# A change to a kernel

A Trainium2 kernel in raw Bass. Each change is traced through the code before it is run; then its result is given, and at the end why.

## The inputs

From the reference program:

~~~python
D_MODEL = 1024
BATCH = 1
SEQ = 256
DEPTH = 1
DN_HEADS = 4
DN_HEAD_DIM = 128
DN_WIDTH = DN_HEADS * DN_HEAD_DIM
DN_CONV = 4
DN_CHUNK = 64
MB_HEADS = 8
MB_HEAD_DIM = 64
MB_WIDTH = MB_HEADS * MB_HEAD_DIM
MB_BLOCK = 256
MB_TOPK = 3
MB_QCHUNK = 32
N_BRANCH = 2
IN_COLS = 4 * DN_WIDTH + 2 * DN_HEADS + 4 * MB_WIDTH + N_BRANCH * D_MODEL
NORM_EPS = 1e-6
LRU_W = 256
LRU_BLOCKS = 4
LRU_BLOCK_W = LRU_W // LRU_BLOCKS
LRU_C = 8.0
CONV_W = 4
MLSTM_HEADS = 4
MLSTM_HEAD_DIM = 64
MLSTM_W = MLSTM_HEADS * MLSTM_HEAD_DIM
MLSTM_CHUNK = 64
SB_HEADS = 4
SB_HEAD_DIM = 64
SB_W = SB_HEADS * SB_HEAD_DIM
SB_BLOCK = 128
FF = ((8 * D_MODEL // 3 + 255) // 256) * 256
EPS = 1e-6
SPLIT_SIZES = (LRU_W, LRU_W, 2 * MLSTM_W, MLSTM_W, MLSTM_W, MLSTM_HEADS, MLSTM_HEADS,
               SB_W, SB_W, SB_W, D_MODEL, D_MODEL, D_MODEL)
IN_COLS_2 = sum(SPLIT_SIZES)
GRID_W = 64
N_MEM = 256
HEAD_DIM = 64
NA_HEADS = 6
NA_WIDTH = NA_HEADS * HEAD_DIM
NA_WIN_ROWS = 8
NA_WIN_COLS = 16
def setup_inputs(seed=0):
    out = dict(first_inputs(seed))
    for name, value in second_inputs(seed + 1).items():
        if name != "x":
            out[name + "_2"] = value
    for name, value in third_inputs(seed + 2).items():
        if name != "x":
            out[name + "_3"] = value
    return out
def setup_inputs(seed=0):
    import zlib
    import numpy as np
    out = dict(_drawn_inputs(seed))
    spreads = {}
    factors = {'g_pre': 3.109,
     'g_post': 3.6,
     'dn_norm_g': 3.835,
     'norm_mix_g_2': 2.998,
     'lru_ba_2': 8.0,
     'lru_bx_2': 8.0,
     'mlstm_ig_b_2': 31.297,
     'norm_mix_g_3': 3.825,
     'norm_mem_g_3': 26.001,
     'na_rpb_3': 35.48,
     'rw_mu_w_3': 33.098,
     'rw_w2_3': 8.598,
     'rw_a0_3': 3.324,
     'rw_k_k_3': 43.4,
     'rw_k_a_3': 4.801,
     'rw_ln_g_3': 45.096,
     'rw_ln_b_3': 43.984,
     'norm_ffn_g_3': 23.167,
     'norm_final_g_3': 8.112,
     'norm_ffn_g_2': 5.696}
    for name, (base, spread) in spreads.items():
        noise = np.random.default_rng([zlib.crc32(name.encode()), seed]).standard_normal(out[name].shape)
        drawn = base * np.exp(spread * noise) if base else spread * noise
        out[name] = jnp.asarray(drawn.astype(out[name].dtype))
    for name, factor in factors.items():
        out[name] = (out[name] * factor).astype(out[name].dtype)
    return out
~~~

## The kernel

This version passes the check below. Parts that the changes do not touch are left out, as marked.

~~~python
from collections import Counter
from contextlib import ExitStack
import concourse.bass as bass
from concourse import mybir
import numpy as np
F32 = mybir.dt.float32
ALU = mybir.AluOpType
ACT = mybir.ActivationFunctionType
AX_X = mybir.AxisListType.X
P = 128
S = 256
TT = S // P
D = 1024
DC = D // P
BANK = 512
TILE = 512
# ... lines 17 to 34 left out
EXP, CAP, EFF = 16, 2 * S // 16, 2 * D
# ... lines 36 to 97 left out
class Chain:
    def __init__(self, engine, sem):
        self.engine, self.sem, self.n = engine, sem, 0
# ... lines 101 to 104 left out
class Chip:
    def __init__(self, nc, ctx, ins):
        self.nc, self.ins = nc, ins
        def sb(name, *shape):
            return ctx.enter_context(nc.sbuf_tensor(name, [P, *shape], F32))
# ... lines 110 to 118 left out
        self.hT = sb("hT", DC, S)
# ... lines 120 to 127 left out
        self.ps = ctx.enter_context(nc.psum_tensor("ps", [P, 8, BANK], F32))
        def sem(name):
            return ctx.enter_context(nc.semaphore(name))
# ... lines 131 to 136 left out
        self.psum_free = [sem(f"psum_free{u}") for u in range(2)]
        self.tiles = [0] * RING
        self.copied = [0] * 2
# ... lines 140 to 144 left out
        self.loads = sem("loads")
# ... lines 146 to 153 left out
        self.earlier = dict(self.stages)
        return self.block
    def wait_finished(self, engine, *names):
        for name in names:
            if self.earlier[name]:
                engine.wait_ge(self.finished[name], self.earlier[name])
# ... lines 160 to 183 left out
class Scratch:
    def __init__(self, k, first_slot=2):
        self.k, self.at, self.end = k, first_slot * SLOT, RING * SLOT
# ... lines 187 to 196 left out
    for slot, before, dst, src in loads:
        sp.wait_ge(k.tile_done[slot], before + 1)
        sp.dma_start(dst, src).then_inc(k.w_landed[slot], 16)
def each_tile(engine, n, first_slot, body, skip=0):
    if n // 2 > skip // 2:
        with engine.Fori(skip // 2, n // 2) as i:
            for u in range(2):
                body(i, u, (first_slot + u) % 2)
    if n % 2 and skip < n:
        body(n // 2, 0, first_slot)
class Stream:
    def __init__(self, k, parts, chunks=DC):
        self.k, self.parts, self.chunks = k, parts, chunks
        for part in parts:
            n = part["tiles"]
            first = k.next_slot
            part["first_slot"] = first
            part["start"], part["copied"] = list(k.tiles), list(k.copied)
            for slot, m in ((first, (n + 1) // 2), (1 - first, n // 2)):
                k.tiles[slot] += m
                k.copied[slot] += m
            k.next_slot = (first + n) % 2
        early = 2
        for part in parts:
            part["skip"] = min(early, part["tiles"])
            assert part["skip"] in (0, 2, part["tiles"])
            early -= part["skip"]
# ... lines 224 to 226 left out
    def ahead(self):
        loads = []
        for part in self.parts:
            for n in range(part["skip"]):
                slot = (part["first_slot"] + n) % 2
                loads.append((slot, part["start"][slot] + n // 2, *self.tile(part, n, slot)))
        return loads
def project(k, hT, stream, narrow=None, vector=None, between=None, sync=None, gpsimd=None, ahead=()):
# ... lines 235 to 247 left out
    def _(sp):
# ... lines 249 to 251 left out
        for n, part in enumerate(stream.parts):
# ... lines 253 to 257 left out
            each_tile(sp, part["tiles"], part["first_slot"], load, skip=part["skip"])
        issue(k, sp, ahead)
    @block.tensor
    def _(pe):
        k.wait_finished(pe, "vector", "scalar", "gpsimd")
        for index, part in enumerate(stream.parts):
            if narrow and index == 1:
                w, out, n, landed = narrow
                pe.wait_ge(k.late_landed, landed)
                for t in range(TT):
                    for c in range(chunks):
                        last = nc.tensor.matmul(k.ps[:, 4, t * n:(t + 1) * n], hT[:, c, t * P:(t + 1) * P], w[:, c, :],
# ... lines 270 to 273 left out
            src = part.get("src", hT)
            def multiply(i, u, slot):
                wt = k.ring[:, slot * SLOT:(slot + 1) * SLOT].rearrange("p (c n) -> p c n", n=TILE)
                pe.wait_ge(k.w_landed[slot], i * 16 + 16 * (part["start"][slot] + 1))
                pe.wait_ge(k.psum_free[slot], i + (part["copied"][slot] + 1))
# ... lines 279 to 290 left out
            each_tile(pe, part["tiles"], part["first_slot"], multiply)
# ... lines 292 to 294 left out
    def _(act):
        k.wait_finished(act, "tensor", "vector", "gpsimd")
        for index, part in enumerate(stream.parts):
# ... lines 298 to 302 left out
            def copy(i, u, slot):
# ... lines 304 to 307 left out
                last.then_inc(k.psum_free[slot], 1)
            each_tile(act, part["tiles"], part["first_slot"], copy)
# ... lines 310 to 324 left out
def wait_copied(k, dve, part):
    first, n = part["first_slot"], part["tiles"]
    for slot, m in ((first, (n + 1) // 2), (1 - first, n // 2)):
        if m:
            dve.wait_ge(k.psum_free[slot], part["copied"][slot] + 1 + m)
# ... lines 330 to 347 left out
def tok_part(k, w, col, width, tiles, rows, at, func=ACT.Copy):
    return {"w": columns(w, col, width), "width": width, "tiles": tiles, "channel_major": False,
            "out": to_tok(k, rows, at, width), "func": func}
def gate_part(k, w, col, tiles, gate, chunk=0):
    def out(n, b):
        return gate[:, bass.ds(n * (TILE // P) + (chunk + 2 * b), 2), :]
    return {"w": columns(w, col, TILE), "width": TILE, "tiles": tiles, "channel_major": True, "out": out, "func": ACT.Sigmoid}
class Merge:
    STEPS = {"branch_read": 12, "branch_done": 10, "merged": 4, "out_done": 3, "stats_ready": 2, "added": 4, "normed": 2, "turned": 4, "hT_act": 2, "hT_dve": 2}
    def __init__(self, k, name, branches, w_out, slots=(0, 1, 2, 3, 4), earlier=None, order=None):
        self.order = order or [(p, b) for p in range(DC // 2) for b in range(len(branches))]
        self.branches, self.loads, self.out = branches, [], []
        for n, br in enumerate(branches):
            slot = slots[n]
            at = slot * SLOT + br.get("at", 0)
            br["weights"] = k.ring[:, at:at + br["chunks"] * D].rearrange("p (c n) -> p c n", n=D)
            br["slot"], br["before"] = slot, None if "landed" in br else k.claim(slot)
            self.loads.append((slot, br["before"], br["weights"], br["w"].rearrange("(c p) n -> p c n", p=P)))
        for half in range(2):
            slot = slots[len(branches) + half]
            before = k.claim(slot)
            self.out.append((slot, before))
            self.loads.append((slot, before, k.slot(slot, D), w_out[half * TILE:(half + 1) * TILE, :].rearrange("(c p) n -> p c n", p=P)))
        self.rows = k.xs
        self.mixed = k.xn[:, :, :].rearrange("p t n -> p (t n)").rearrange("p (c s) -> p c s", s=S)
        self.before = self.STEPS if earlier else Counter()
        m = earlier
        self.branch_done, self.branch_read, self.merged, self.out_done = \
            (m.branch_done, m.branch_read, m.merged, m.out_done) if m else [k.sem(f"{name}_{what}") for what in ("branch_done", "branch_read", "merged", "out_done")]
        self.stats_ready, self.added, self.normed = (m.stats_ready, m.added, m.normed) if m else [k.sem(f"{name}_{what}") for what in ("stats_ready", "added", "normed")]
        self.turned, self.hT_act, self.hT_dve = (m.turned, m.hT_act, m.hT_dve) if m else [k.sem(f"{name}_{what}") for what in ("turned", "hT_act", "hT_dve")]
# ... lines 379 to 406 left out
def merge_branches(k, dve, m):
    nc = k.nc
    done = 0
    for i, (p, b) in enumerate(m.order):
        br = m.branches[b]
        pair = slice(2 * p, 2 * p + 2)
# ... lines 413 to 418 left out
        gate = br["gate"][:, pair, :]
        if b == 0:
            nc.vector.tensor_tensor(m.mixed[:, pair, :], sums, gate, ALU.mult).then_inc(m.branch_read, 1)
            continue
        nc.vector.tensor_tensor(gate, sums, gate, ALU.mult).then_inc(m.branch_read, 1)
        dve.wait_ge(m.branch_read, m.before["branch_read"] + i + 1)
        add = nc.vector.tensor_tensor(m.mixed[:, pair, :], m.mixed[:, pair, :], gate, ALU.add)
# ... lines 426 to 429 left out
def output_product(k, pe, m, t, h, c):
    if (t, h) == (0, 0) and c % 2 == 0:
        pe.wait_ge(m.merged, m.before["merged"] + c // 2 + 1)
    slot, before = m.out[c // 4]
    if (t, h) == (0, 0) and c % 4 == 0:
        pe.wait_ge(k.w_landed[slot], 16 * (before + 1))
    product = k.nc.tensor.matmul(k.ps[:, 4 + 2 * t + h, :], m.mixed[:, c, t * P:(t + 1) * P], k.slot(slot, D)[:, c % 4, h * BANK:(h + 1) * BANK],
                                 start=c == 0, stop=c == DC - 1)
    if (t, h) == (1, 1) and c % 4 == 3:
        product.then_inc(k.tile_done[slot], 1)
    elif c == DC - 1:
        product.then_inc(m.out_done, 1)
# ... lines 442 to 447 left out
def turned_scalar(k, act, m, t, gain):
    act.wait_ge(m.turned, m.before["turned"] + 2 * t + 1)
    for c in range(DC // 2):
        last = k.nc.scalar.activation(k.hT[:, c, t * P:(t + 1) * P], k.ps[:, 4 + 2 * t, c * P:(c + 1) * P], ACT.Copy, scale=gain(c))
    last.then_inc(m.hT_act, 1)
def turned_vector(k, dve, m, t, gain):
    dve.wait_ge(m.turned, m.before["turned"] + 2 * t + 2)
    for c in range(DC // 2, DC):
        last = k.nc.vector.tensor_scalar(k.hT[:, c, t * P:(t + 1) * P], k.ps[:, 5 + 2 * t, (c - DC // 2) * P:(c - DC // 2 + 1) * P], gain(c), None, ALU.mult)
    last.then_inc(m.hT_dve, 1)
class MergeStats:
    def __init__(self, k):
        self.sums, self.half, self.root, self.rstd = [k.stat[:, 8 * n:8 * n + 8] for n in range(4)]
# ... lines 461 to 464 left out
def first_merge(k, m, tiles, ahead):
    nc = k.nc
    st = MergeStats(k)
    gate, gain = k.tok[:, 1536:1536 + D], k.tok[:, 2560:2560 + D]
    junk = m.branches[1]["gate"][:, :, :].rearrange("p c s -> p (c s)").rearrange("p (t n) -> p t n", t=TT)
# ... lines 470 to 477 left out
    def _(sp):
        k.wait_finished(sp, "tensor", "vector", "scalar", "gpsimd")
        sp.dma_start(gate, k.ins["b_ada"][:, 2 * D:3 * D].partition_broadcast(P).rearrange("p a n -> p (a n)")).then_inc(gain_landed, 16)
# ... lines 481 to 486 left out
    def _(pe):
# ... lines 488 to 502 left out
        def project_rows(tile, bank, t, chunks):
            for c in chunks:
                last = nc.tensor.matmul(k.ps[:, bank, 0:tile["width"]], k.hT[:, c, t * P:(t + 1) * P], k.slot(tile["slot"], TILE)[:, c, 0:tile["width"]],
# ... lines 506 to 522 left out
    def _(dve):
# ... lines 524 to 526 left out
        k.vchain(nc.vector.tensor_tensor(gate, gate, k.ps[:, 4:6, :].rearrange("p b n -> p (b n)"), ALU.add))
        nc.vector.tensor_tensor(gain, gain, gate, ALU.mult).then_inc(row_read, 1)
# ... lines 529 to 543 left out
    def _(act):
# ... lines 545 to 568 left out
        for t in range(TT):
# ... lines 570 to 579 left out
            nc.scalar.activation(rows[:, t, S:2 * S], k.ps[:, 2 * t + 1, 0:S], ACT.Sigmoid)
# ... lines 581 to 599 left out
def convolve(k, dve, first, chunks, weights, dst):
    nc = k.nc
    for tap in range(4):
        for c in range(chunks):
            src = k.chan[:, first + c, PAD - 3 + tap:PAD - 3 + tap + S]
            if tap == 0:
                last = nc.vector.tensor_scalar(dst[:, c, 0:S], src, weights(tap, c), None, ALU.mult)
            else:
                last = nc.vector.scalar_tensor_tensor(out=dst[:, c, 0:S], in0=src, scalar=weights(tap, c),
                                                      in1=dst[:, c, 0:S], op0=ALU.mult, op1=ALU.add)
# ... lines 610 to 617 stand in the diff
            slot = k.next_slot
            k.next_slot = 1 - slot
# ... lines 620 to 626 stand in the diff
            w = k.slot(slot, TILE)
            for n in range(TILE // P):
                unit = 2 * i + n // 2
# ... lines 630 to 636 stand in the diff
                    elif c == DC - 1 and n == 3:
                        product.then_inc(k.tile_done[slot], 1)
                    yield
    def copy(self, k, act, unit):
        slot, before, gate = self.tiles[unit // 2]
        if unit % 2 == 0:
            act.wait_ge(self.done, unit // 2 + 1)
# ... lines 644 to 650 stand in the diff
    def diagonal(bank, at, lhs, rhs, g):
        for m in range(4):
            for q in (low, high):
                last = nc.tensor.matmul(k.ps[q, bank, at + m * 64:at + (m + 1) * 64], lhs[q, 4 * g + m, :], rhs[q, 4 * g + m, :], start=True, stop=True)
        return last
    for n in range(1, 6):
        before = 4 * (n - 1)
        for g in range(2):
            if n > 1:
                pe.wait_ge(k.inverse_updates, before - 2 + g + 1)
# ... lines 661 to 667 left out
    before = 4 * 5
# ... lines 669 to 684 left out
    def sums(bank, at=0):
        return k.ps[:, bank, at:at + 256].rearrange("p (m n) -> p m n", m=4)
    for n in range(1, 6):
        before = 4 * (n - 1)
# ... lines 689 to 695 left out
    before = 4 * 5
# ... lines 697 to 705 left out
def matrices(ap):
    def f(n, m=None):
        a = ap[:, n * P:(n + (m or 1)) * P]
        return a if m is None else a.rearrange("p (m n) -> p m n", m=m)
# ... lines 710 to 740 left out
def head(k, x, ahead):
# ... lines 742 to 808 left out
    def _(act):
        k.wait_finished(act, "tensor", "vector", "gpsimd")
        for u in range(2):
            act.sem_inc(k.psum_free[u], 1)
# ... lines 813 to 828 left out
        for c in (2, 3, 6, 7):
            act.wait_ge(k.products, X_TURNED + c // 2 + 1)
            act.wait_ge(k.vectors, MOD[c // 4])
            nc.scalar.activation(k.hT[:, c, :], chunk(c), ACT.Identity, bias=shift(c), scale=scale(c))
        k.finish(act, "scalar")
    @block.vector
    def _(dve):
# ... lines 836 to 841 left out
        for half in range(2):
# ... lines 843 to 854 left out
            for c in (4 * half, 4 * half + 1):
                dve.wait_ge(k.products, X_TURNED + c // 2 + 1)
                nc.vector.tensor_scalar(k.hT[:, c, :], chunk(c), scale(c), shift(c), ALU.mult, ALU.add)
        k.finish(dve, "vector")
    k.advance(pools=1, products=DC // 2 + 3, vectors=1 + TT + 4, activations=2 + MOD_TILES // 2)
class FirstScratch(Scratch):
    def __init__(self, k):
        super().__init__(k)
        n8 = 8 * P
        self.qkv = self.take(12 * S).rearrange("p (c s) -> p c s", s=S)
        self.norms = self.take(8 * S)
        self.tok = self.take(2 * TT * 512)
        self.k_tok, self.v_tok = [self.tok[:, n * n8:(n + 1) * n8].rearrange("p (m n) -> p m n", m=8) for n in range(2)]
        self.A_at = self.take(2 * n8)
        self.A, self.A_t = matrices(self.A_at[:, 0:n8]), matrices(self.A_at[:, n8:2 * n8])
        self.U, self.X, self.Y, self.qk, self.u_new = [matrices(self.take(n8)) for _ in range(5)]
        self.vb, self.kb = matrices(self.norms[:, 0:n8]), matrices(self.norms[:, n8:2 * n8])
        self.kd = matrices(self.take(4 * P))
        self.gain = self.take(P)
        self.beta, self.g, self.g_neg, self.G, self.eG, self.eGr, self.t1, self.t2 = [k.stat[:, 8 * n:8 * n + 8] for n in range(8)]
        self.ea, self.G_neg = k.stat[:, 64:68], k.stat[:, 72:80]
def delta_inputs(k, s, parts):
# ... lines 877 to 947 left out
    def softplus_and_beta(act):
# ... lines 949 to 952 left out
        nc.scalar.activation(th(s.beta), k.small[:, :, 0:4], ACT.Sigmoid).then_inc(k.activations, 1)
# ... lines 954 to 1027 left out
def delta_and_attention(k, s, fill, qT, kT, v, scale, mask, gate, out, yT, ahead):
# ... lines 1029 to 1062 left out
    turned, copied, mixed, finished = [k.sem(f"moba_{what}") for what in ("turned", "copied", "mixed", "finished")]
    y_turned, zeroed = k.sem("first_y_turned"), k.sem("delta_zeroed")
    block = k.next_stage()
    @block.sync
    def _(sp):
        k.wait_finished(sp, "tensor", "vector", "scalar", "gpsimd")
        issue(k, sp, fill.loads[2:])
        issue(k, sp, ahead)
    @block.gpsimd
    def _(pool):
        k.wait_finished(pool, "tensor", "vector", "scalar")
        nc.gpsimd.memset(Y(0, 8)[high, :, 0:64], 0.0).then_inc(zeroed, 1)
# ... lines 1075 to 1085 stand in the diff
        spend(10)
        pe.wait_ge(triangles, 1)
        invert_tensor(k, pe, spend, d_t, a21_t, d_x, d_y, d_u)
        spend(3)
        pe.wait_ge(whole_done, 2)
        pe.wait_ge(zeroed, 1)
        for n in range(8):
            nc.tensor.matmul(k.ps[:, 4 + n // 4, (n % 4) * P:(n % 4 + 1) * P], Y(n), vb(n), start=True, stop=True)
            if n == 3:
                for h in range(4):
                    last = nc.tensor.matmul(k.ps[:, 6, h * P:(h + 1) * P], kb(4 + h), Y(4 + h), start=True, stop=True)
# ... lines 1097 to 1142 left out
        def mix(u):
            pe.wait_ge(copied, u + 1)
# ... lines 1145 to 1186 left out
    def _(dve):
# ... lines 1188 to 1228 left out
        def finish(u):
# ... lines 1230 to 1232 left out
            nc.vector.tensor_tensor(by_parity(y_mb, u), by_parity(y_mb, u), by_parity(gate, u), ALU.mult).then_inc(finished, 1)
# ... lines 1234 to 1258 left out
    def _(act):
# ... lines 1260 to 1263 left out
        def copy(u):
# ... lines 1265 to 1267 left out
            nc.scalar.copy(probs_t[u], k.ps[:, b:b + n // BANK, :].rearrange("p b n -> p (b n)")).then_inc(copied, 1)
# ... lines 1269 to 1292 left out
def first_layer(k, x):
# ... lines 1294 to 1304 left out
    fill = GateFill(k, "first_gates", [(w[0, :, 4104 + n * TILE:4104 + (n + 1) * TILE], k.gates(2, n // 2)[:, n % 2 * 4:n % 2 * 4 + 4, :]) for n in range(4)])
    s = FirstScratch(k)
    beside, counts = delta_inputs(k, s, (*stream.parts[0:3], stream.parts[5]))
    project(k, k.hT, stream, narrow=(k.narrow_w[:, 0:64].rearrange("p (c n) -> p c n", n=8), k.small[:, :, 0:8], 8, 16 * LATE), ahead=fill.loads[0:2], **beside)
    k.advance(**counts)
    m = Merge(k, "first", [
        {"rows": lambda c: k.chan[:, c, PAD:PAD + S], "w": k.ins["w_proj_dn"][0], "chunks": 4, "gate": k.gates(2, 0)},
        {"rows": lambda c: k.chan[:, 4 + c, PAD:PAD + S], "w": k.ins["w_proj_mb"][0], "chunks": 4, "gate": k.gates(2, 1)},
# ... lines 1313 to 1318 left out
    tiles = second_layer_first_tiles(k)
# ... lines 1320 to 1327 left out
class SecondScratch(Scratch):
    def __init__(self, k):
        super().__init__(k, first_slot=3)
        self.qk = self.take(4 * S).rearrange("p (c s) -> p c s", s=S)
        self.xa = self.take(2 * S).rearrange("p (c s) -> p c s", s=S)
        self.gates_w = self.take(2 * 2 * P).rearrange("p (w c n) -> p w c n", w=2, c=2)
        self.lru = [self.take(2 * S).rearrange("p (c s) -> p c s", s=S) for _ in range(5)]
        self.diag = self.take(8 * P).rearrange("p (m n) -> p m n", n=P)
        self.w_s = [self.take(4 * (t + 1) * P).rearrange("p (h n) -> p h n", h=4) for t in range(TT)]
        self.w_t = [self.take(4 * (t + 1) * P).rearrange("p (j h q) -> p j h q", j=t + 1, h=4) for t in range(TT)]
        self.z, self.mag_z = [self.take(4 * (S + P)).rearrange("p (h n) -> p h n", h=4) for _ in range(2)]
        self.sp = k.xs[:, :, :].rearrange("p t n -> p (t n)")[:, 0:4 * (S + P)].rearrange("p (h n) -> p h n", h=4)
        self.f, self.mag, self.i, self.b, self.rows = [k.stat[:, 8 * n:8 * n + 8] for n in range(5)]
        self.rate, self.lru_mag = k.stat[:, 64:66], k.stat[:, 66:68]
def lru_and_weights(k, s, parts, out):
# ... lines 1343 to 1349 left out
    SOFTPLUS, GATES, DECAYS, ROOT, GELU = [a0 + n for n in (1, 2, 3, 4, 5)]
# ... lines 1351 to 1383 left out
    def gates(act):
        act.wait_ge(k.products, GATE_SUMS)
        for c in range(2):
            nc.scalar.activation(r[:, c, :], k.ps[:, 6, c * S:(c + 1) * S], ACT.Sigmoid, bias=k.col("lru_ba_2", c))
            last = nc.scalar.activation(i[:, c, :], k.ps[:, 7, c * S:(c + 1) * S], ACT.Sigmoid, bias=k.col("lru_bx_2", c))
# ... lines 1389 to 1446 left out
def memory_and_sticks(k, s, fill, out, yT, m):
# ... lines 1448 to 1460 left out
    def pair(g):
# ... lines 1462 to 1464 left out
    turned, copied, mixed, finished = [k.sem(f"mlstm_{what}") for what in ("turned", "copied", "mixed", "finished")]
    z_done, z_read, kept, summed, inside, summed_up = [k.sem(f"sticks_{what}") for what in ("z_done", "z_read", "kept", "summed", "inside", "summed_up")]
    passed, exps, sticks_done, y_copied, y_turned = [k.sem(f"sticks_{what}") for what in ("passed", "exps", "done", "y_copied", "y_turned")]
    block = k.next_stage()
    @block.sync
    def _(sp):
        k.wait_finished(sp, "tensor", "vector", "scalar", "gpsimd")
        issue(k, sp, m.loads[2:3])
        sp.dma_start(*m.loads[1][2:]).then_inc(m.branches[1]["landed"], 16)
        issue(k, sp, fill.loads[2:])
# ... lines 1475 to 1485 stand in the diff
                half = slice(64 * (h % 2), 64 * (h % 2) + 64)
                last = nc.tensor.matmul(k.ps[:, score_bank[t] + h % 2, h // 2 * S:h // 2 * S + keys], qk[half, h // 2, t * P:(t + 1) * P],
                                        qk[half, 2 + h // 2, 0:keys], start=True, stop=True)
            last.then_inc(scored, 1)
        def turn_weights(t):
            pe.wait_ge(weights, t + 1)
            for j in range(t + 1):
                for h in range(4):
                    last = nc.tensor.transpose(k.ps[:, turned_bank[t] + j, h * P:(h + 1) * P], w_s[t][:, h, j * P:(j + 1) * P], k.const("ident"))
            last.then_inc(turned, 1)
        def mix(t):
            pe.wait_ge(copied, t + 1)
# ... lines 1498 to 1539 left out
        pe.wait_ge(copied, 2)
# ... lines 1541 to 1561 left out
    def _(dve):
# ... lines 1563 to 1588 left out
        def read_sticks(g):
            dve.wait_ge(z_done, g + 1)
            k.vchain(nc.vector.tensor_scalar(z[:, pair(g)], k.ps[:, 4 + 2 * g:6 + 2 * g, 0:W], SB_D ** -0.5, None, ALU.mult))
            softplus_vector(k, dve, z[:, pair(g)], mag[:, pair(g)]).then_inc(z_read, 1)
        def keep(g):
            dve.wait_ge(kept, g + 1)
            k.vchain(nc.vector.scalar_tensor_tensor(out=sp_[:, pair(g)], in0=z[:, pair(g)], scalar=0.0, in1=mag[:, pair(g)], op0=ALU.max, op1=ALU.add))
            nc.vector.tensor_tensor(sp_[:, pair(g), 0:P], sp_[:, pair(g), 0:P], over(k.const("upper_strict"), 2), ALU.mult)
            nc.vector.tensor_tensor(sp_[:, pair(g), S:W], sp_[:, pair(g), S:W], over(k.const("upper_strict"), 2), ALU.mult).then_inc(inside, 1)
        def pass_on(g):
            dve.wait_ge(summed, g + 1)
            k.vchain(nc.vector.tensor_tensor(z[:, pair(g)], z[:, pair(g)], k.ps[:, 4 + 2 * g:6 + 2 * g, 0:W], ALU.subtract))
            nc.vector.tensor_tensor(z[:, pair(g), 0:P], z[:, pair(g), 0:P], over(k.const("neg_not_upper_strict"), 2), ALU.add)
            nc.vector.tensor_tensor(z[:, pair(g), S:W], z[:, pair(g), S:W], over(k.const("neg_not_upper_strict"), 2), ALU.add).then_inc(passed, 1)
# ... lines 1603 to 1619 left out
    def _(act):
# ... lines 1621 to 1625 left out
        def copy(t):
            act.wait_ge(turned, t + 1)
            nc.scalar.copy(w_t[t].rearrange("p j h q -> p (j h q)"), k.ps[:, turned_bank[t]:turned_bank[t] + t + 1, :].rearrange("p b n -> p (b n)")).then_inc(copied, 1)
        def softplus(g):
            act.wait_ge(z_read, g + 1)
            softplus_scalar(k, mag[:, pair(g)]).then_inc(kept, 1)
        def exponential(g):
            act.wait_ge(passed, g + 1)
            nc.scalar.activation(z[:, pair(g)], z[:, pair(g)], ACT.Exp).then_inc(exps, 1)
# ... lines 1635 to 1661 left out
def second_merge_and_ffn(k, m, dst, stream, early, ahead):
    nc = k.nc
    st = MergeStats(k)
    junk = m.branches[1]["gate"][:, :, :].rearrange("p c s -> p (c s)").rearrange("p (t n) -> p t n", t=TT)
    gain_of = lambda c: k.col("norm_ffn_g_2", c)
    part, = stream.parts
    n_tiles, first, start, free = part["tiles"], part["first_slot"], part["start"], part["copied"]
# ... lines 1669 to 1702 left out
    def turned_copied(engine, n):
        engine.wait_ge(k.psum_free[slot_of(n)], free[slot_of(n)] + n // 2 + 2)
    def raw(n, g, kh):
        return ffn_slot(k, slot_of(n))[:, g, kh * half_dc:(kh + 1) * half_dc, :]
    def tokens(t, kh):
        return k.hT[:, kh * half_dc:(kh + 1) * half_dc, t * P:(t + 1) * P]
# ... lines 1709 to 1802 left out
    def _(act):
# ... lines 1804 to 1807 left out
        def turned_copy(n):
            act.wait_ge(turned, n + 1)
            nc.scalar.copy(dst[:, 2 * S * n:2 * S * (n + 1)], k.ps[:, turn_bank(n), :]).then_inc(k.psum_free[slot_of(n)], 1)
# ... lines 1811 to 1895 left out
class FfnOut:
    def __init__(self, k):
        self.tiles, self.loads = [], []
        for slot, first, n in ((2, 0, 4), (3, 4, 4), (4, 8, 4), (5, 12, 4), (0, 16, 4), (1, 20, 2)):
            before = k.claim(slot)
            self.tiles.append((slot, before, first, n))
            w = k.ins["w_ffn_out_2"][0][first * P:(first + n) * P, :].rearrange("(c p) n -> p c n", p=P)
            self.loads.append((slot, before, k.slot(slot, D)[:, 0:n, :], w))
        self.early, self.late = self.loads[0:4], self.loads[4:6]
        self.out_done, self.added, self.scaled, self.stats_ready, self.twice_ready, self.weighed = [
            k.sem(f"ffn_{what}") for what in ("out_done", "added", "scaled", "stats_ready", "twice_ready", "weighed")]
        self.normed, self.turned, self.hT_act, self.hT_dve = [k.sem(f"ffn_{what}") for what in ("normed", "turned", "hT_act", "hT_dve")]
        self.gain_landed = k.sem("ffn_gain_landed")
        self.before = Counter()
        self.rows = k.xn
# ... lines 1911 to 1918 left out
def ffn_out(k, f, act_t, first, ahead):
# ... lines 1920 to 1936 left out
    def _(pe):
        k.wait_finished(pe, "vector", "scalar", "gpsimd")
        def product(t, h, c, order):
# ... lines 1940 to 1945 left out
        for c in order:
            for h in range(2):
                last = product(0, h, c, order)
# ... lines 1949 to 1951 left out
        for c in order[0:16]:
            for h in range(2):
                last = product(1, h, c, order)
# ... lines 1955 to 1957 left out
        for c in order[16:22]:
            last = product(1, 0, c, order)
        last.then_inc(f.out_done, 1)
        for c in order[16:22]:
            if c == order[18]:
                turn_normed(k, pe, f, 0)
            last = product(1, 1, c, order)
            if c in (11, 15):
                last.then_inc(k.tile_done[f.tile_of(c)[0]], 1)
        def project_rows(bank, t, chunks):
            for c in chunks:
                last = nc.tensor.matmul(k.ps[:, bank, 0:first["width"]], k.hT[:, c, t * P:(t + 1) * P], k.slot(first["slot"], TILE)[:, c, 0:first["width"]],
# ... lines 1970 to 2050 left out
def second_layer(k, stream):
    nc, w = k.nc, k.ins["w_in_2"]
    s = SecondScratch(k)
    fill = GateFill(k, "second_gates", [(w[0, :, 2312 + n * TILE:2312 + (n + 1) * TILE], k.gates(3, n // 2)[:, n % 2 * 4:n % 2 * 4 + 4, :]) for n in range(2, 6)])
    beside, counts = lru_and_weights(k, s, stream.parts[0:2], k.chan[:, 0:2, PAD:PAD + S])
    project(k, k.hT, stream, ahead=fill.loads[0:2], **beside)
    k.advance(**counts)
    names = ("w_out_lru_2", "w_out_mlstm_2", "w_out_sb_2")
    m = Merge(k, "second", [{"rows": lambda c, n=n: k.chan[:, (0, 4, 6)[n] + c, PAD:PAD + S], "w": k.ins[name][0], "chunks": 2,
                             "gate": k.gates(3, n), **({"at": 2 * D, "landed": k.sem("second_b_landed")} if n == 1 else {})} for n, name in enumerate(names)],
# ... lines 2061 to 2081 left out
class RwkvScratch:
    def __init__(self, k):
        n6 = 6 * S
        first = 2 * SLOT
        def chans(n):
            return k.ring[:, first + n * n6:first + (n + 1) * n6].rearrange("p (d s) -> p d s", s=S)
        self.r, self.kt, self.v, self.b, self.a, self.w_log, self.L, self.prod = [chans(n) for n in range(8)]
        at = first + 8 * n6
        self.tmp = k.ring[:, at:at + 10 * S].rearrange("p (c s) -> p c s", s=S)
        at += 10 * S
        self.lora = k.ring[:, at:at + 2 * RW_W].rearrange("p (d n) -> p d n", d=2)
        at += 2 * RW_W
        self.lat = k.ring[:, at:at + 2 * S].rearrange("p (d s) -> p d s", d=2)
        at += 2 * S
        self.lat_g = k.ring[:, at:at + S]
        assert at + S <= RING * SLOT
        self.g_w = k.lora_g[:, :]
        self.decay_c = k.stat[:, 0:24].rearrange("p (d j) -> p d j", j=4)
        self.rk = k.stat[:, 24:48]
        W = RW_M * 64
        def squares(ap):
            return ap.rearrange("p (m n) -> p m n", n=64)
        self.A_t, self.X, self.Y, self.U, self.ak = [squares(k.ring[:, n * W:(n + 1) * W]) for n in range(5)]
        at = first + 5 * n6
        self.rb = squares(k.ring[:, at:at + W])
        self.rkm = squares(k.chan[:, 6:16, :].rearrange("p c s -> p (c s)")[:, 0:W])
        at += W
        self.tokens = [k.ring[:, at + n * TT * 768:at + (n + 1) * TT * 768].rearrange("p (d n) -> p d n", n=P) for n in range(4)]
        assert 5 * W <= first and at + 4 * TT * 768 <= RING * SLOT
        self.XA = k.ring[:, first + n6:first + 2 * n6].rearrange("p (d n) -> p d n", n=P)
        self.XW, self.Z, self.W1 = [squares(k.ring[:, first + (2 + n) * n6:first + (3 + n) * n6]) for n in range(3)]
        self.y, self.bonus = self.U, self.ak
        self.bias = [k.ring[:, n:n + NA_H * S].rearrange("p (h n) -> p h n", h=NA_H) for n in (first + 4 * n6, first + 6 * n6)]
        self.bias_landed, self.bias_ready = k.sem("bias_landed"), k.sem("bias_ready")
        rest = Scratch(k, first_slot=0)
        rest.at = first + 7 * n6
        self.scores = [rest.take(3 * S) for _ in range(2)]
        self.probs_t = [rest.take(3 * S) for _ in range(2)]
        self.gain, self.offset = rest.take(RW_W), rest.take(RW_W)
        self.sq, self.extra = [rest.take(TT * RW_W).rearrange("p (t n) -> p t n", t=TT) for _ in range(2)]
def mem_rows(k):
    return k.xn[:, :, :].rearrange("p t n -> p (t n)").rearrange("p (c s) -> p c s", s=S)
def rwkv_inputs(k, s, shifted_parts):
# ... lines 2125 to 2221 left out
    def latent(act):
        act.wait_ge(k.vectors, MIXED)
        nc.scalar.activation(lat_g, k.chan[:, 16, PAD:PAD + S], ACT.Sigmoid)
# ... lines 2225 to 2239 left out
    def sigmoids(dst, bias, t):
        def read(act):
            act.wait_ge(k.products, (W_SUMS, A_SUMS)[t])
            for n in range(6):
                nc.scalar.activation(dst[:, n, :], k.ps[:, 4 + n // 2, n % 2 * S:(n % 2 + 1) * S], ACT.Sigmoid, bias=k.col(bias, n))
            nc.scalar.copy(k.tokens(768)[:, t, RW_W:2 * RW_W], k.ps[:, 7, 0:RW_W]).then_inc(k.activations, 1)
        return read
# ... lines 2247 to 2376 left out
        before = v0 + 2 * GROUPS * 4
# ... lines 2378 to 2394 left out
        before = p0 + 2 * GROUPS * 4
# ... lines 2396 to 2570 left out
def group_norm_and_attentions(k, s, fill, out, branch_loads):
# ... lines 2572 to 2578 left out
    scored, shifted, probs, turned, copied, mixed, finished = [k.sem(f"third_{what}") for what in (
# ... lines 2580 to 2585 left out
    def bank(u):
        return 6 - 2 * (u % 2)
# ... lines 2588 to 2600 left out
    block = k.next_stage()
    @block.sync
    def _(sp):
        k.wait_finished(sp, "tensor", "vector", "scalar", "gpsimd")
        sp.dma_start(gain, k.ins["rw_ln_g_3"].partition_broadcast(P).rearrange("p a n -> p (a n)")).then_inc(gains_landed, 16)
        sp.dma_start(offset, k.ins["rw_ln_b_3"].partition_broadcast(P).rearrange("p a n -> p (a n)")).then_inc(gains_landed, 16)
        sp.wait_ge(rows_summed, 2)
        issue(k, sp, fill.loads[1:2])
        issue(k, sp, (branch_loads[0], branch_loads[2]))
        issue(k, sp, fill.loads[2:4])
# ... lines 2611 to 2621 stand in the diff
                nc.tensor.matmul(k.ps[:, 4 + 2 * n + t, 0:RW_W], k.const("ident"), both[:, t, 0], start=True, stop=False)
                last = nc.tensor.matmul(k.ps[:, 4 + 2 * n + t, 0:RW_W], k.const("anti"), both[:, 1 - t, 1], start=False, stop=True)
            last.then_inc(rows_summed, 1)
        def score(u):
            if u < 2:
                pe.wait_ge(rows_read, u + 1)
            else:
                pe.wait_ge(finished, u - 1)
            t, r = tile(u), u % 2
            if u < LOCAL:
                pe.wait_ge(s.bias_ready, t + 1)
# ... lines 2633 to 2648 left out
        def mix(u):
            pe.wait_ge(copied, u + 1)
# ... lines 2651 to 2800 left out
    def _(act):
# ... lines 2802 to 2805 left out
        def copy(u):
            act.wait_ge(turned, u + 1)
            n = TT * half(u) * P
            nc.scalar.copy(s.probs_t[u % 2][:, 0:n], k.ps[:, bank(u):bank(u) + 2, :].rearrange("p b n -> p (b n)")[:, 0:n]).then_inc(copied, 1)
# ... lines 2810 to 2836 left out
class Annex:
    def __init__(self, k, tiles):
        chan = k.chan[:, :, :].rearrange("p c s -> p (c s)")[:, 0:SLOT]
        self.places = {6: k.constants[:, LASTING_CONSTANTS:LASTING_CONSTANTS + SLOT], 7: chan, 8: k.tok[:, 0:SLOT], 9: k.tok[:, SLOT:2 * SLOT]}
        beyond = k.chan[:, :, :].rearrange("p c s -> p (c s)")[:, SLOT:SLOT + D]
        self.split = {10: [k.x[:, 0, :], k.x[:, 1, :], beyond, k.tok[:, 2 * SLOT:2 * SLOT + D]]}
        self.held = [*self.places, *self.split]
        self.landed = k.sem("annex_landed")
        self.all_landed = 16 * (len(self.places) + 4 * len(self.split))
        self.done = k.sem("annex_done")
        self.tiles = tiles
# ... lines 2848 to 2856 left out
    tiles = []
# ... lines 2858 to 2860 left out
def third_merge_and_experts(k, m, ahead, tiles, annex, out):
# ... lines 2862 to 2870 left out
    QUARTER, LAST_BANKS = BANK // 2, (7, 3)
# ... lines 2872 to 2880 left out
    hT = k.hT[:, :, :].rearrange("p c s -> p (c s)")
    xn = k.xn[:, :, :].rearrange("p t n -> p (t n)")
    gated, hidden_rows = hT[:, 0:TILE], hT[:, TILE:2 * TILE]
    act_t = hT[:, 2 * TILE:3 * TILE].rearrange("p (i j n) -> p i j n", i=4, j=4)
# ... lines 2885 to 2894 left out
    GATES, NJ = DC // 2, EFF // TILE
# ... lines 2896 to 2922 left out
    def tile_is_done(engine, e, q, opening=False):
# ... lines 2924 to 2969 left out
    def _(pe):
        k.wait_finished(pe, "vector", "scalar", "gpsimd")
        def gather(hot, chunks, bank=GATHERED):
# ... lines 2973 to 2981 left out
        def logits(t, chunks, turned):
# ... lines 2983 to 2985 left out
            for c in chunks:
                last = nc.tensor.matmul(k.ps[:, LOGITS + t, 0:EXP], k.hT[:, c, t * P:(t + 1) * P], router[:, c, :], start=c == 0, stop=c == DC - 1)
            if chunks[-1] == DC - 1:
                last.then_inc(k.products, 1)
        def last_product(quarter, c):
            slot, _ = m.out[c // 4]
            at = BANK + quarter * QUARTER
            product = nc.tensor.matmul(k.ps[:, LAST_BANKS[quarter], 0:QUARTER], m.mixed[:, c, P:2 * P], k.slot(slot, D)[:, c % 4, at:at + QUARTER],
                                       start=c == 0, stop=c == DC - 1)
            if quarter and c % 4 == 3:
                product.then_inc(k.tile_done[slot], 1)
            elif c == DC - 1:
                product.then_inc(m.out_done, 1)
# ... lines 2999 to 3038 left out
        for bank, src, ready in ((CHOSEN_PLACES, chosen, CHOSEN), (PLACES, number, NUMBERED)):
# ... lines 3040 to 3069 left out
        def release(product, q, opening):
            if opening and q in annex.held:
                product.then_inc(annex.done, 1)
            else:
                product.then_inc(k.tile_done[ring_place(q, opening)[0]], 1)
# ... lines 3075 to 3080 left out
        def down_products(e, j, h, opening):
            for i in range(4):
                last = nc.tensor.matmul(k.ps[32 * i:32 * i + 32, Y + h, :], act_t[:, i, j, :],
                                        down_row(2 * GATES + j, i, opening)[:, h * BANK:(h + 1) * BANK], start=j == 0, stop=j == NJ - 1)
            if (j, h) == (NJ - 1, 0):
                last.then_inc(first_half, 1)
            return last
        def last_tile_and_ways(e):
            j = NJ - 1
# ... lines 3090 to 3100 left out
        def expert(e, opening=False, closing=False):
            for n in range(GATES):
# ... lines 3103 to 3106 left out
                for g, bank in enumerate((GATE, UP)):
# ... lines 3108 to 3111 left out
                    for cc in range(2):
                        if opening and q == 0:
                            pe.wait_ge(xe_ready, cc + 1)
                        for j in range(NJ):
# ... lines 3116 to 3119 left out
                    if closing and n >= GATES // 2:
# ... lines 3121 to 3125 left out
                if not opening and not closing:
# ... lines 3127 to 3134 left out
            for i in range(4):
                last = nc.tensor.transpose(k.ps[:, TURNED, i * P:(i + 1) * P], hidden_rows[:, i::4], k.const("ident"))
            last.then_inc(turned, 1)
            turn_way(e)
            pe.wait_ge(act_ready, e + 1)
            pe.wait_ge(y_copied[1], e + 1)
            for j in range(NJ - 1 if closing else NJ):
                q = 2 * GATES + j
                landed(e, q, opening)
                for h in range(2):
                    if j == 0 and h == 1 and not closing and not opening:
# ... lines 3146 to 3152 stand in the diff
                        pe.wait_ge(hot_ready, 1)
                    last = gather(hot_next, (2 * j, 2 * j + 1), UP)
                    if j == NJ - 1:
                        last.then_inc(gathered, 1)
            if closing:
                last_tile_and_ways(e)
                return
            pe.wait_ge(way_ready, e + 1)
            for h in range(2):
                pe.wait_ge(y_copied[h], e + 2)
# ... lines 3163 to 3167 left out
        expert(EXP - 1, closing=True)
        k.finish(pe, "tensor")
    @block.scalar
    def _(act):
        k.wait_finished(act, "tensor", "vector", "gpsimd")
        def gate(e, opening=False):
# ... lines 3174 to 3190 left out
        gate(0, True)
        down(0)
        result(0, True)
        with act.Fori(1, EXP) as e:
            gate(e)
# ... lines 3196 to 3214 left out
    def _(dve):
# ... lines 3216 to 3231 left out
        def copy_rows(t, h):
            dve.wait_ge(m.turned, m.before["turned"] + 2 * t + h + 1)
            nc.vector.tensor_copy(k.hT[:, 4 * h:4 * h + 4, t * P:(t + 1) * P], k.ps[:, 4 + 2 * t + h, :].rearrange("p (c s) -> p c s", s=P)).then_inc(m.hT_dve, 1)
# ... lines 3235 to 3242 left out
        def copy_quarter(quarter):
            dve.wait_ge(m.turned, m.before["turned"] + 4 + quarter)
            c = 4 + 2 * quarter
            nc.vector.tensor_copy(k.hT[:, c:c + 2, P:2 * P], k.ps[:, LAST_BANKS[quarter], 0:QUARTER].rearrange("p (c s) -> p c s", s=P)).then_inc(m.hT_dve, 1)
# ... lines 3247 to 3340 left out
    before = k.claim(slot)
# ... lines 3342 to 3354 left out
        q_part, k_part, keys, values,
        *[gate_part(k, w, 2816 + n * TILE, 1, k.gates(3, n // 2), n % 2 * 4) for n in range(2)],
    ])
def memory_keys(k):
    return k.xs[:, 0, 0:2 * S].rearrange("p (c s) -> p c s", s=S)
def memory_values(k):
    return k.xs[:, 0, 2 * S:4 * S].rearrange("p (t n) -> p t n", t=TT)
def third_layer(k, stream, out):
    w = k.ins["w_in_3"]
    s = RwkvScratch(k)
    beside, counts = rwkv_inputs(k, s, stream.parts[0:2])
# ... lines 3366 to 3372 stand in the diff
        {"rows": lambda c: k.chan[:, 6 + c, PAD:PAD + S], "w": k.ins["w_branch_rw_3"][0], "chunks": 3, "gate": k.gates(3, 1)},
        {"rows": lambda c: k.chan[:, 3 + c, PAD:PAD + S], "w": k.ins["w_branch_mem_3"][0], "chunks": 2, "gate": k.gates(3, 2)},
    ], k.ins["w_out_3"][0], slots=(2, 0, 3, 1, 4), earlier=k.merge)
    group_norm_and_attentions(k, s, fill, k.xn, m.loads)
    tiles = expert_tiles(k)
    annex = Annex(k, tiles)
    ahead = [(u, k.tiles[u], k.slot(u, TILE).rearrange("p c n -> p (c n)"), tiles[u](0)) for u in (5, 2, 0, 3, 1, 4)]
    third_merge_and_experts(k, m, ahead, tiles, annex, out)
def program(nc, x, ins, out):
    with ExitStack() as ctx:
        k = Chip(nc, ctx, ins)
# ... lines 3384 to 3400 left out
~~~

## The check

Each version is built for the chip and then run in the instruction-level simulator with its race detector on. The run must end, and the outputs must be finite and agree with the reference within bounds. A version can fail by a data race, a semaphore race, a deadlock, NaN or inf, wrong values, a read of memory that it has not written, or a refusal by the build. The simulator fills memory that was never written with NaN and refuses most reads of bytes that still belong to an earlier tile.

## Change 1, to the kernel above

~~~diff
--- before.py
+++ after.py
@@ -610,8 +610,8 @@
         k.vchain(last)
 class GateFill:
     UNITS = 2
-    def __init__(self, k, name, tiles, first_slot=None):
-        self.tiles, self.loads = [], []
+    def __init__(self, k, name, tiles, first_slot=None, first_bank=None):
+        self.tiles, self.loads, self.first_bank = [], [], first_bank
         if first_slot is not None:
             k.next_slot = first_slot
         for w, gate in tiles:
@@ -620,7 +620,11 @@
             before = k.claim(slot)
             self.tiles.append((slot, before, gate))
             self.loads.append((slot, before, k.slot(slot, TILE), w.rearrange("(c p) n -> p c n", p=P)))
+        if first_bank is None:
+            self.first_bank = 2 * self.tiles[0][0]
         self.done, self.read = k.sem(f"{name}_done"), k.sem(f"{name}_read")
+    def bank(self, unit):
+        return (unit + self.first_bank) % 4
     def products(self, k, pe):
         for i, (slot, before, gate) in enumerate(self.tiles):
             pe.wait_ge(k.w_landed[slot], 16 * (before + 1))
@@ -630,7 +634,7 @@
                 if n % 2 == 0 and unit >= 4:
                     pe.wait_ge(self.read, unit - 3)
                 for c in range(DC):
-                    product = k.nc.tensor.matmul(k.ps[:, unit % 4, n % 2 * S:(n % 2 + 1) * S], w[:, c, n * P:(n + 1) * P], k.hT[:, c, :],
+                    product = k.nc.tensor.matmul(k.ps[:, self.bank(unit), n % 2 * S:(n % 2 + 1) * S], w[:, c, n * P:(n + 1) * P], k.hT[:, c, :],
                                                  start=c == 0, stop=c == DC - 1)
                     if c == DC - 1 and n == 1:
                         product.then_inc(self.done, 1)
@@ -644,7 +648,7 @@
         else:
             act.wait_ge(k.tile_done[slot], before + 2)
         pair = slice(unit % 2 * 2, unit % 2 * 2 + 2)
-        k.nc.scalar.activation(gate[:, pair, :], k.ps[:, unit % 4, :].rearrange("p (c s) -> p c s", s=S), ACT.Sigmoid).then_inc(self.read, 1)
+        k.nc.scalar.activation(gate[:, pair, :], k.ps[:, self.bank(unit), :].rearrange("p (c s) -> p c s", s=S), ACT.Sigmoid).then_inc(self.read, 1)
 def invert_tensor(k, pe, spend, A_t, A21_t, X, Y, U):
     nc = k.nc
     low, high = slice(0, 64), slice(64, 128)
@@ -1075,11 +1079,13 @@
         k.finish(pool, "gpsimd")
     @block.tensor
     def _(pe):
-        k.wait_finished(pe, "vector", "scalar", "gpsimd")
         more = fill.products(k, pe)
         def spend(n):
             for _ in range(n):
                 next(more, None)
+        pe.wait_ge(k.psum_free[fill.first_bank // 2], k.copied[fill.first_bank // 2] + 1)
+        spend(3)
+        k.wait_finished(pe, "vector", "scalar", "gpsimd")
         for n in range(8):
             last = nc.tensor.transpose(k.ps[:, 4 + n // 4, (n % 4) * P:(n % 4 + 1) * P], A(n), k.const("ident"))
         last.then_inc(a_turned, 1)
@@ -1475,11 +1481,13 @@
         issue(k, sp, m.loads[0:1])
     @block.tensor
     def _(pe):
-        k.wait_finished(pe, "vector", "scalar", "gpsimd")
         more = fill.products(k, pe)
         def spend(n):
             for _ in range(n):
                 next(more, None)
+        pe.wait_ge(k.psum_free[fill.first_bank // 2], k.copied[fill.first_bank // 2] + 1)
+        spend(3)
+        k.wait_finished(pe, "vector", "scalar", "gpsimd")
         def score(t):
             keys = (t + 1) * P
             for h in range(4):
@@ -2611,11 +2619,12 @@
         issue(k, sp, branch_loads[1:2])
     @block.tensor
     def _(pe):
-        k.wait_finished(pe, "vector", "scalar", "gpsimd")
         more = fill.products(k, pe)
         def spend(n):
             for _ in range(n):
                 next(more, None)
+        spend(4)
+        k.wait_finished(pe, "vector", "scalar", "gpsimd")
         def sum_rows(n, src):
             both = src.rearrange("p (h t d c) n -> p t d c h n", h=2, t=TT, d=2)
             for t in range(TT):
@@ -3146,7 +3155,7 @@
                         pe.wait_ge(xe_ready, e + GATES + 2)
                     last = down_products(e, j, h, opening)
                 release(last, q, opening)
-                if closing:
+                if closing and j < NJ - 2:
                     idle_products(UP)
                 if opening:
                     if j == 0:
@@ -3366,7 +3375,7 @@
     project(k, k.hT, stream, **beside)
     k.advance(**counts)
     fill = GateFill(k, "third_gates", [(w[0, :, 2816 + n * TILE:2816 + (n + 1) * TILE], k.gates(3, n // 2)[:, n % 2 * 4:n % 2 * 4 + 4, :]) for n in range(2, 6)],
-                    first_slot=0)
+                    first_slot=0, first_bank=3)
     rwkv(k, s, fill, k.xn)
     m = Merge(k, "third", [
         {"rows": lambda c: k.chan[:, c, PAD:PAD + S], "w": k.ins["w_branch_na_3"][0], "chunks": 3, "gate": k.gates(3, 0)},
~~~

### Trace

1. The hunks in order.
 - `GateFill.__init__` gains `first_bank`; by default it is `2 * self.tiles[0][0]`.
 - `bank(unit)` returns `(unit + self.first_bank) % 4`; it replaces `unit % 4` in the matmul that writes PSUM and in the activation that reads it.
 - `delta_and_attention` and `memory_and_sticks`: PE now waits on `psum_free[first_bank // 2]`, runs `spend(3)`, then reaches `wait_finished`.
 - `group_norm_and_attentions`: PE runs `spend(4)` before `wait_finished`, with no `psum_free` wait.
 - `expert`: `idle_products(UP)` is called on fewer trips.
 - `third_layer`: the fill gets `first_bank=3`.

2. Bank map of the fill. With 4 tiles of 4 column groups, `unit = 2 * i + n // 2` runs 0 to 7. For `first_bank` 0 the banks are 0,1,2,3,0,1,2,3; for 2 they are 2,3,0,1,2,3,0,1; for 3 they are 3,0,1,2,3,0,1,2. Unit 4 shares unit 0's bank and waits `read >= 1`. Unit 5 waits 2, and unit 7 waits `read >= 4`, which is unit 3's copy. Reuse distance stays 4, so the same wait protects every rotated bank. The copier calls the same `self.bank(unit)`, so reader and writer agree.

3. Is `first_bank` set on all paths? The list assignment stores the argument, and `if first_bank is None` runs after the tile loop, when `tiles[0]` exists. `slot = k.next_slot` is 0 or 1, since it becomes `1 - slot`. The default is therefore 0 or 2, and `first_bank // 2` is that slot, a legal index into the two `psum_free` semaphores.

4. Size of the early work. The `yield` stands at the indentation of `if c == DC - 1`, inside the `c` loop, so each step is one matmul. `spend(3)` does c = 0,1,2 of n = 0, unit 0; `spend(4)` does c = 0..3. Only one bank is written, columns 0:256, and neither `done` nor `tile_done` is incremented. No `read` wait is reached, so these steps need nothing from ACT in the new stage. A later `next` continues at c = 3 with `start` false, adding to the same group. A `start` elsewhere only clears bits in its own bank and quadrants, as the Trainium skill's PSUM page states, so products issued to banks 4 to 7 between them leave the open group alone.

5. First layer, semaphore count. Head does `act.sem_inc(k.psum_free[u], 1)`, and `Stream` adds every future tile to `k.copied[slot]` when constructed. Each stream copy ends with `last.then_inc(k.psum_free[slot], 1)`. After all copies the value is `1 + copied[slot]`, exactly the new threshold. For a part with start count 0 and 3 tiles in slot 0, copies take it from 1 to 4 and the wait is 4. `multiply` uses `i + (copied + 1)` and `wait_copied` uses `copied + 1 + m`, the same base.

6. Could the threshold be beyond reach? It would be if another `Stream` were built before this stage is traced. In `first_layer`, `tiles = second_layer_first_tiles(k)` stands after the left-out lines that must hold the attention call; in the second layer the FFN stream is passed only to `second_merge_and_ffn`, a later stage. `claim` in `GateFill` works on tile counts, and `multiply` treats `copied` separately. The exact construction lines are left out, but nothing printed puts a stream in between.

7. Does that wait cover the bank? Project's slot holds 512 by 256 results, or 2 by 512, which is two banks; the narrow product takes bank 4 and other side sums are printed in 4 to 7. So slot s matches banks 2s and 2s+1, and bank `2 * slot` is released by `psum_free[slot]`. The lines choosing it (279 to 290) are left out, but the width and the four lower banks agree. The chosen slot is the one following the last tile, so its final copy is the older one. The other slot's last two banks may still be being copied while the three matmuls run; those are different banks, which the Trainium skill's PSUM page says do not collide. The waits that `wait_finished` gave for them still come before `spend` reaches unit 1.

8. Operands read early. `w` needs `w_landed[slot] >= 16 * (before + 1)`, and that wait is inside the generator, hence moved along with it. `fill.loads[0:2]` are issued as project's `ahead`, so the load does not depend on the new stage. `hT` was written by the stage before project; project's PE already executed `k.wait_finished(pe, "vector", "scalar", "gpsimd")` for that, and project only reads it. The early matmuls write no SBUF. The race candidate here closes.

9. Second layer. `qk` scores, z and mixing all come after `wait_finished`, as before. The fill has 4 tiles (`range(2, 6)`), with the same counts and the same `ahead=fill.loads[0:2]`. The conclusions of steps 4 to 8 carry over.

10. Third layer, weights. `first_slot=0`; `group_norm` issues `fill.loads[1:2]` and `[2:4]`, so load 0 comes from `rwkv(k, s, fill, k.xn)`, which receives the fill. `y` is U at ring 3W, beyond slot 0 if W is 1536 (4608 against 4096), and its slot 1 neighbour load waits `rows_summed >= 2`. PE's own `w_landed[0]` wait covers load 0, so the early reads need no row from slot 1.

11. Third layer, bank 3. Question: can a VectorE or ScalarE read of bank 3 from the end of `rwkv` still be running when PE starts unit 0? No `psum_free` wait stands here; safety needs PE to have waited in `rwkv` on the last reader of bank 3. Those lines are left out. The explicit choice of bank 3, where a default would have given 0, fits a bank that is already drained, but this is not shown by a printed line. It stays open as the main risk.

12. Rotation against other users of banks 0 to 3 in these stages. Printed products use 4 to 7: `4 + n // 4`, `6`, `bank(u)` of 6 or 4 with its neighbour, `4 + 2 * n + t`. Other uses, such as `turned_bank`, are left out. The old rotation also touched all four banks throughout.

13. `idle_products(UP)`: NJ is 2048 / 512 = 4, and closing runs j = 0,1,2. The condition `j < 2` drops only j = 2. The name and argument show filler products into UP, with no result taken from the call; `release` and the waits stay outside it. No increment is visibly lost.

14. Weighing. No printed line yields a certain failure. The riskiest fully shown access is the early write to bank `2 * slot`, closed by `pe.wait_ge(k.psum_free[...], k.copied[...] + 1)`. The remaining doubt is bank 3 in the third layer, a possible race with a reader in `rwkv`. The forecast is a pass, with that race as the leading alternative.

Verdict before the run: it passes the check (chance of passing: 71 in 100).

### Result

The version passed the check.

## Why change 1 passed

A near version failed with a data race:

~~~text
PsumBankConflict: PSUM bank conflict (core 0): PE WRITE(ps) and the earlier Activation READ(ps) both use PSUM bank 0, partitions 0-31, and nothing orders them: the earlier instruction is Activation instruction #65 and engine PE is only synchronized with Activation instructions through #46.
Prior Instruction I-649 : ACT Activation wait:S[tile_done0]>=6 out=[dt.float32@tok_set+512:[[9216, 128], [1, 512]]] in=[dt.float32@ps_set:[[4096, 128], [1, 512]], 0, 1, 0] func=ActivationFunctionType.Copy 
[cut]
~~~

From that version to this one:

~~~diff
--- before.py
+++ after.py
@@ -611,5 +611,5 @@
 class GateFill:
     UNITS = 2
-    def __init__(self, k, name, tiles, first_slot=None, first_bank=0):
+    def __init__(self, k, name, tiles, first_slot=None, first_bank=None):
         self.tiles, self.loads, self.first_bank = [], [], first_bank
         if first_slot is not None:
@@ -621,4 +621,6 @@
             self.tiles.append((slot, before, gate))
             self.loads.append((slot, before, k.slot(slot, TILE), w.rearrange("(c p) n -> p c n", p=P)))
+        if first_bank is None:
+            self.first_bank = 2 * self.tiles[0][0]
         self.done, self.read = k.sem(f"{name}_done"), k.sem(f"{name}_read")
     def bank(self, unit):
@@ -1082,4 +1084,5 @@
             for _ in range(n):
                 next(more, None)
+        pe.wait_ge(k.psum_free[fill.first_bank // 2], k.copied[fill.first_bank // 2] + 1)
         spend(3)
         k.wait_finished(pe, "vector", "scalar", "gpsimd")
@@ -1483,4 +1486,5 @@
             for _ in range(n):
                 next(more, None)
+        pe.wait_ge(k.psum_free[fill.first_bank // 2], k.copied[fill.first_bank // 2] + 1)
         spend(3)
         k.wait_finished(pe, "vector", "scalar", "gpsimd")
~~~

The place most open to breakage is the early `spend(3)`, now ahead of PE's `k.wait_finished(pe, "vector", "scalar", "gpsimd")`. Its matmuls write a PSUM bank that ScalarE's copies in `project` may still be reading, and the stage wait that ordered them now comes later.

What keeps it right is `pe.wait_ge(k.psum_free[fill.first_bank // 2], k.copied[fill.first_bank // 2] + 1)`. Each copy of a slot ends in `last.then_inc(k.psum_free[slot], 1)`, and `head` adds one, so that value means every copy of that slot is done. The default `2 * self.tiles[0][0]` ties the first bank to the fill's first slot, so bank and semaphore belong together.

The near version had `first_bank=0` and no such wait. Its message shows a PE write and Activation #65, a `Copy` read of `ps` into `tok_set`, both on bank 0, with PE synchronized only through #46. The wait is exactly the missing order. The part of the message shown does not name the PE instruction; likely it is one of the `spend(3)` matmuls.

The deciding rule is the PSUM page's: two engines must not use one bank and quadrant at once, reads included. The simulator's message agrees.

On a chip. No chip run of this version is shown, and a pass in the simulator leaves that open.

The trace in hindsight. Steps 5 and 7 decided it: the threshold `1 + copied[slot]`, and its cover of the bank.

Step 7's "slot s matches banks 2s and 2s+1" was inferred, since the selecting lines are left out; the pass agrees with it. Step 7 also takes the fill's first slot to be the older one, which `first + n` in `Stream` supports; the wait's cover of the bank does not depend on it.

Step 6 (stream construction order), step 10 ("if W is 1536"), step 11 (bank 3 at the end of `rwkv`) and step 12 rested on left-out lines. The pass settles step 11's doubt for the simulator: no conflict was found there. Step 13 took `idle_products` from its name.

To carry over. When matmuls are moved ahead of a stage wait, check that a semaphore still orders them after the last ScalarE or VectorE read of the very PSUM bank they write, and that the bank chosen belongs to the semaphore awaited.
